# A change to a kernel

A Trainium2 kernel in raw Bass. Each change is traced through the code before it is run; then its result is given, and at the end why.

## The inputs

From the reference program:

~~~python
D_MODEL = 1024
BATCH = 1
SEQ = 256
DEPTH = 2
D_MIX = D_MODEL
HEAD_DIM = 64
M_WIDTH = D_MIX // 2
M_HEAD_DIM = 128
M_HEADS = M_WIDTH // M_HEAD_DIM
M_CHUNK = 64
CONV_W = 4
B_WIDTH = D_MIX // 4
B_HEADS = B_WIDTH // HEAD_DIM
MOBA_BLOCK = 256
MOBA_TOPK = 3
N_WIDTH = D_MIX // 4
N_HEADS = N_WIDTH // HEAD_DIM
CMP_LEN = 32
CMP_STRIDE = 16
CMP_HIDDEN = 128
SEL_BLOCK = 64
SEL_TOPK = 16
WINDOW = 512
Q_BLOCK = 64
D_FF = 4 * D_MODEL
ROPE_THETA = 500000.0
ROT_DIM = HEAD_DIM // 4
NORM_EPS = 1e-6
NEG = -1e30
BIG = 1e9
SPLITS = ((M_WIDTH,) * 4 + (M_HEADS, M_HEADS)
          + (B_WIDTH,) * 3
          + (N_WIDTH,) + (HEAD_DIM,) * 6
          + (3 * N_HEADS,))
D_IN = sum(SPLITS)
SPLIT_POINTS = tuple(int(v) for v in np.cumsum(SPLITS)[:-1])
GRID_W = 64
CTX_LEN = 256
N_MIXERS = 2
N_HEADS_2 = 8
N_KV_HEADS = 2
HEAD_DIM_2 = D_MODEL // N_HEADS_2
KV_REP = N_HEADS_2 // N_KV_HEADS
QKV_DIM = (N_HEADS_2 + 2 * N_KV_HEADS) * HEAD_DIM_2
Q_BLOCK_2 = 128
N_MOD = 6
def setup_inputs(seed=0):
    out = dict(first_inputs(seed))
    for name, value in second_inputs(seed + 1).items():
        if name != "x":
            out[name + "_2"] = value
    return out
def setup_inputs(seed=0):
    import zlib
    import numpy as np
    out = dict(_drawn_inputs(seed))
    spreads = {}
    factors = {'m_norm': 5.06,
     'moba_qk_norm': 8.0,
     'nsa_q_norm': 8.0,
     'nsa_k_norm': 8.0,
     'cmp_pe': 8.0,
     'norm_mix': 3.067,
     'ctx_2': 4.45,
     'norm1_gain_2': 8.0,
     'norm2_gain_2': 8.0,
     'q_norm_gain_2': 8.0,
     'k_norm_gain_2': 8.0,
     'attn_sinks_2': 8.0}
    for name, (base, spread) in spreads.items():
        noise = np.random.default_rng([zlib.crc32(name.encode()), seed]).standard_normal(out[name].shape)
        drawn = base * np.exp(spread * noise) if base else spread * noise
        out[name] = __import__('jax').numpy.asarray(drawn.astype(out[name].dtype))
    for name, factor in factors.items():
        out[name] = (out[name] * factor).astype(out[name].dtype)
    return out
~~~

## The kernel

This version passes the check below. Parts that the changes do not touch are left out, as marked.

~~~python
from contextlib import ExitStack
import numpy as np
import concourse.bass as bass
from concourse import mybir
P = 128
F32 = mybir.dt.float32
U32 = mybir.dt.uint32
ALU = mybir.AluOpType
ACT = mybir.ActivationFunctionType
AX = mybir.AxisListType.X
D = 1024
KT = D // P
S = 256
NT = S // P
DEPTH = 2
# ... lines 16 to 18 left out
MW, MH, MD = 512, 4, 128
HD = 64
NG = 22
# ... lines 22 to 27 left out
CMP_H = 128
H2, KV2, HD2 = 8, 2, 128
# ... lines 30 to 35 stand in the diff
    parts = {}
    i = np.arange(P)
# ... lines 38 to 49 left out
    half = HD2 // 2
# ... lines 51 to 59 left out
    sel = np.zeros((P, 4, P))
    for h in range(4):
        sel[h, h] = 1.0
# ... lines 63 to 65 left out
    at = 0
# ... lines 67 to 71 left out
class Lane:
    def __init__(self, sem):
        self.sem, self.n, self.steps, self.seen = sem, 0, [], {}
    def waits(self, after):
        need = {}
        todo = list(after)
        while todo:
            a = todo.pop()
            if a is None:
                continue
            if isinstance(a, list):
                todo += a
                continue
            sem, v = a
            key = id(sem)
            if self.seen.get(key, 0) < v and (key not in need or need[key][1] < v):
                need[key] = (sem, v)
        for key, (_, v) in need.items():
            self.seen[key] = v
        return list(need.values())
    def do(self, fn, *after):
        self.n += 1
        self.steps.append((fn, self.waits(after), self.sem, 1))
        return (self.sem, self.n)
    def dma(self, count, out, in_, *after, scattered=False):
        count.n += 16
        self.steps.append((lambda e: e.dma_start(out, in_, allow_slow_non_contiguous=scattered), self.waits(after), count.sem, 16))
        return (count.sem, count.n)
    def play(self, e):
        for fn, waits, sem, by in self.steps:
# ... lines 102 to 107 stand in the diff
class Turns:
    def __init__(self, bufs):
        self.bufs, self.free, self.i = bufs, [[] for _ in bufs], 0
    def take(self):
        i = self.i % len(self.bufs)
        self.i += 1
        free, self.free[i] = self.free[i], None
        assert free is not None, "a buffer is taken before its last reader is known"
        return i, self.bufs[i], free
    def done(self, i, *counts):
        self.free[i] = list(counts)
# ... lines 119 to 125 stand in the diff
    def sem(self):
        self.used += 1
        return self.sems[self.used - 1]
    def count(self):
        return Count(self.sem())
    def play_pool(self, e):
        self.pool.play(e)
        if self.soft:
            for c in self.soft:
                e.wait_ge(c.sem, c.n)
            e.dma_reset()
    def run(self):
        with self.nc.Block() as block:
            block.sync(lambda e: self.sp.play(e))
            block.scalar(lambda e: self.act.play(e))
            block.vector(lambda e: self.dve.play(e))
            block.gpsimd(self.play_pool)
            block.tensor(lambda e: self.pe.play(e))
        self.nc.all_engine_barrier(sems_to_clear=range(self.sems[0].num, self.sems[self.used - 1].num + 1))
class Stream:
    def __init__(self, st, ring, plan):
        self.st, self.ring, self.plan = st, ring, plan
        self.counts = [st.count() for _ in ring]
        self.short = st.count()
        if any(len(p) > 2 for p in plan):
            st.soft.append(self.short)
        self.loaded, self.asked, self.at = [], 0, 0
        for _ in ring:
            self.load()
# ... lines 155 to 166 left out
    def take(self):
        self.at += 1
        return self.loaded[self.at - 1]
    def done(self, *counts):
        self.load(*counts)
def mm_group(pairs):
    def fn(e):
        last = None
        for out, terms in pairs:
# ... lines 176 to 181 stand in the diff
        last = None
# ... lines 183 to 188 stand in the diff
        return lambda e: e.tensor_scalar(out, a, s1, None, op0)
    return lambda e: e.tensor_scalar(out, a, s1, s2, op0, op1)
def tt(out, a, b, op):
    return lambda e: e.tensor_tensor(out, a, b, op)
def stt(out, a, s, b, op0, op1):
    return lambda e: e.scalar_tensor_tensor(out=out, in0=a, scalar=s, in1=b, op0=op0, op1=op1)
# ... lines 195 to 198 left out
def cp(out, a):
    return lambda e: e.tensor_copy(out, a)
def af(out, a, func, bias=None, scale=1.0, acc=None):
    def fn(e):
        kw = {} if acc is None else {"accum_out": acc}
        if bias is not None:
            kw["bias"] = bias
        return e.activation(out, a, func, scale=scale, **kw)
    return fn
def flat(ap, pattern, **kw):
    return ap.rearrange(pattern, **kw)
def wide(ap, shape, *axes):
    for a in axes:
# ... lines 212 to 221 stand in the diff
def sigmoid_of(st, out, a, *after):
    t = st.dve.do(ts(out, a, -EXP_MAX, None, ALU.max), *after)
# ... lines 224 to 226 left out
def first_block(st, sb, A, C, x, ring, l):
    pe, dve, act, pool, sp = st.pe, st.dve, st.act, st.pool, st.sp
    at = lambda name: A[name][bass.DynSlice(l, 1)]
    ident = C("ident")
    chunk = lambda w, c0, n: (lambda slot: slot[:, 0:KT * n].rearrange("p (k n) -> p k n", k=KT),
                              w.rearrange("o (k p) n -> p (o k) n", p=P)[:, :, c0:c0 + n])
    w_in, w_out, w1, w2 = at("w_in"), at("w_out"), at("w_ff1"), at("w_ff2")
    nat_w = [(NAT0 - 8, 476), (NAT0 - 8 + 476, 476), (NAT0 - 8 + 952, NAT + 8 - 952)]
    plan = [chunk(w_in, 0, 512), chunk(w_in, 512, 512), chunk(w_in, 1024, 512), chunk(w_in, 1536, 512)]
# ... lines 236 to 243 left out
    hT = sb["hT"]
# ... lines 245 to 250 left out
    QN = arena[:, 0:3072].rearrange("p (t s d) -> p t s d", t=NT, d=HD)
    QT = arena[:, 3072:6144].rearrange("p (s n) -> p s n", n=S)
# ... lines 253 to 263 left out
    par = st.count()
# ... lines 265 to 278 left out
    cols = sb["cols"]
    i, ps, free = st.ps.take()
# ... lines 281 to 289 left out
        ss, rs = sm(NT), sm(NT)
        a = [act.do(af(hn[:, t, :], x[:, t, :], ACT.Square, acc=ss[:, t:t + 1]), *after) for t in range(NT)]
        r = rms_scale(st, rs, ss, D, NT, C("m05")[:, 0:NT], a)
        ready = []
# ... lines 294 to 305 left out
        w, landed = ws.take()
        last = []
        for half in range(2):
# ... lines 309 to 324 left out
    def natural(out, w, landed, c0, n, off=0):
        i, ps, free = st.ps.take()
# ... lines 327 to 329 left out
    w, landed = ws.take()
    i, ps, t = natural(None, w, landed, 0, MW)
# ... lines 332 to 335 left out
    w, landed = ws.take()
    i, ps, t = natural(None, w, landed, 0, MW)
# ... lines 338 to 343 left out
    w, landed = ws.take()
    gi, gps, free = st.ps.take()
    gates = pe.do(mm_group([(gps[0:MH, 0, g * S:(g + 1) * S], [(w[:, k, g * MH:(g + 1) * MH], hT[:, k, :]) for k in range(KT)])
                            for g in range(2)]), landed, ready_h, free)
    i, ps, t = natural(None, w, landed, 8, 468)
# ... lines 349 to 353 left out
        w, landed = ws.take()
        n = nat_w[c + 1][1]
        i, ps, t = natural(None, w, landed, 0, n)
# ... lines 357 to 373 left out
    i, ps, free = st.ps.take()
# ... lines 375 to 381 left out
    bi, bps, free = st.ps.take()
    sel = C("sel").rearrange("p (h m) -> p h m", h=4)
# ... lines 384 to 406 left out
        i, ps, free = st.ps.take()
# ... lines 408 to 422 left out
    scr = sq[:, 0:NT * MW].rearrange("p (t n) -> p t n", t=NT)
# ... lines 424 to 433 left out
    rs = sm(NT * NG)
# ... lines 435 to 461 left out
    have_QT = []
    for q in range(6):
        i, ps, free = st.ps.take()
# ... lines 465 to 471 left out
        for half in range(2):
# ... lines 473 to 477 left out
    w, landed = ws.take()
    i, ps, free = st.ps.take()
# ... lines 480 to 488 left out
    i, ps, free = st.ps.take()
# ... lines 490 to 501 left out
    i, ps, free = st.ps.take()
# ... lines 503 to 507 left out
    i, ps, free = st.ps.take()
# ... lines 509 to 527 left out
    i, ps, free = st.ps.take()
# ... lines 529 to 532 left out
    i, ps, free = st.ps.take()
# ... lines 534 to 542 left out
    bufs = Turns([attn[:, 0:3072], attn[:, 3072:6144]])
    bufs.free = [[roped, mixed[0], hidden], [roped, mixed[0], hidden]]
# ... lines 545 to 585 left out
    ready = []
    for t in range(NT):
        i, ps, free = st.ps.take()
# ... lines 589 to 596 left out
        w, landed = ws.take()
        i, ps, t = natural(None, w, landed, 0, 512)
        ws.done(t)
        xv = x[:, :, c * 512:(c + 1) * 512]
        added = dve.do(tt(xv, xv, ps[:, :, :], ALU.add), t, ready)
# ... lines 602 to 606 left out
        w, landed = ws.take()
        i, ps, free = st.ps.take()
# ... lines 609 to 618 left out
    acc = (p0, p1)
    for c in range(8):
        w, landed = ws.take()
        def fn(e, c=c, w=w):
            for f in range(4):
                for t in range(NT):
                    for half in range(2):
# ... lines 626 to 631 stand in the diff
        xv = x[:, tl, :].rearrange("p (b n) -> p b n", b=2)
        fin = dve.do(tt(xv, xv, acc[tl][:, :, :], ALU.add), t)
    return fin
def in_turn(steps, width):
    waiting, running = list(steps), []
    while waiting or running:
        while waiting and len(running) < width:
            running.append(waiting.pop(0))
        for g in list(running):
            try:
# ... lines 642 to 657 stand in the diff
        used[0] += n
        return small[:, used[0] - n:used[0]]
    par = st.count()
    crow, gains, qkg, sub, sink = sb["crow"], sb["gains"], sb["qkg"], sb["sub"], sb["sink"]
# ... lines 662 to 668 left out
    have = act.dma(par, sub[:, 0:2, :], A["peer_sub_keys_2"][layer].rearrange("a k d -> k a d"))
    bias = Turns([(b, st.count()) for b in (sb["brow"][:, j, :] for j in range(3))])
    ws = Stream(st, sb["ring"], plan)
    i, ps, free = st.ps.take()
# ... lines 673 to 676 left out
    have_sub = dve.do(cp(sub[:, 2:4, :].rearrange("p a n -> p (a n)"), ps[:, 0, P:3 * P]), t)
    st.ps.done(i, have_sub)
    sg = sm(16)
# ... lines 680 to 687 stand in the diff
            b = act.dma(count, brow, A["ada_b_2"][layer:layer + 1, (first + c) * 512:(first + c + 1) * 512].to_broadcast([2, 512]), bfree, *after)
# ... lines 689 to 718 stand in the diff
    def transpose_H(g, *after):
        i, ps, free = st.ps.take()
# ... lines 721 to 724 left out
    def project(w, landed, tiles, after):
        i, ps, free = st.ps.take()
        t = pe.do(mm_group([(ps[:, j, :], [(hT[:, k, g * P:(g + 1) * P], w[:, k, :]) for k in range(KT)])
# ... lines 728 to 740 stand in the diff
            st.ps.done(i, e)
            have_Y.append(e)
# ... lines 743 to 755 stand in the diff
        if h0 == 0:
            t = dve.do(ts(r, r, HD2 ** -0.5, None, ALU.mult), t)
        for j, g in enumerate(tiles):
            y = Y[:, g, h0 * HD2:(h0 + nh) * HD2].rearrange("p (h d) -> p h d", d=HD2)
            a = dve.do(tt(y, y, wide(r[:, j * nh:(j + 1) * nh], [P, nh, HD2], 2), ALU.mult), t)
            a = dve.do(tt(y, y, qkg[:, gain:gain + 1, :].to_broadcast([P, nh, HD2]), ALU.mult), a, have)
# ... lines 762 to 768 stand in the diff
            tab = lambda name: wide(C(name)[:, g * 64 + a * 32:g * 64 + a * 32 + 32], [P, 10, 32], 1)
# ... lines 770 to 773 left out
            v = dve.do(tt(ta[3], y2, tab("cos2"), ALU.mult))
# ... lines 775 to 790 stand in the diff
    stat = sm(12)
    done = {g: [] for g in q_tiles}
# ... lines 793 to 796 left out
        mx, den, ex = (stat[:, 4 * j + a:4 * j + a + 1] for a in range(3))
        i, ps, free = st.ps.take()
        a = pe.do(mm_group([(ps[:, 0, 0:nk], [(QT[:, h, g * P:(g + 1) * P], QT[:, H2 + h // 4, lo:4 * P])])]), have_QT, free)
        src = ps[:, 0, 0:nk]
# ... lines 801 to 817 left out
        i, ps, free = st.ps.take()
# ... lines 819 to 822 left out
        i, ps, free = st.ps.take()
# ... lines 824 to 831 left out
    ready = [transpose_H(g, done[g]) for g in q_tiles]
    prod = Turns([bufs[:, 0:1024].rearrange("p (t n) -> p t n", t=2), bufs[:, 1024:2048].rearrange("p (t n) -> p t n", t=2)])
    all_done = [x_ for g in q_tiles for x_ in done[g]]
    prod.free = [all_done, all_done]
    res = []
    for c in range(2):
        w, landed = ws.take()
        for g in q_tiles[::2]:
# ... lines 840 to 847 left out
            prod.done(bi, e)
# ... lines 849 to 858 stand in the diff
        w, landed = ws.take()
# ... lines 860 to 903 stand in the diff
ALL = 1 << 20
class LoopLane(Lane):
    def waits(self, after):
        flatten, todo = [], list(after)
        while todo:
            a = todo.pop(0)
            if isinstance(a, list):
                todo = a + todo
            elif a is not None:
                flatten.append(a)
        best = {}
        for a in flatten:
            key = (id(a[0]), len(a) == 3)
            if self.seen.get(key, 0) < a[1] and (key not in best or best[key][1] < a[1]):
                best[key] = a
        now = {key[0] for key in [*self.seen, *best] if not key[1]}
        best = {key: a for key, a in best.items() if not (key[1] and key[0] in now)}
        for key, a in best.items():
            self.seen[key] = a[1]
        return list(best.values())
    def play_turn(self, e, f, per_turn, go):
        for fn, waits, sem, by in self.steps:
# ... lines 926 to 929 left out
            for w, v in zip(waits, values):
                e.wait_ge(w[0], v)
            fn(e).then_inc(sem, by)
def weights(st, rt, g, *after):
    dve, act = st.dve, st.act
    dots, w, z1, z2 = rt["dots"], rt["w"], rt["z1"], rt["z2"]
    t = dve.do(tt(z1, dots, dots, ALU.mult), *after)
    t = dve.do(ts(z1, z1, GELU_C * 0.044715, GELU_C, ALU.mult, ALU.add), t)
    t = dve.do(tt(z1, z1, dots, ALU.mult), t)
    t = dve.do(ts(z1, z1, -EXP_MAX, None, ALU.max), t)
    t = act.do(af(z2, z1, ACT.Exp, scale=-1.0), t)
    t = dve.do(ts(z2, z2, 1.0, None, ALU.add), t)
    t = dve.do(lambda e: e.reciprocal(z2, z2), t)
    t = dve.do(tt(w, dots, z2, ALU.mult), t)
    return dve.do(tt(w, w, g, ALU.mult), t)
def gather_row(ring_slot, tab, idx, k, layer):
    return lambda e: e.indirect_dma_start(out=ring_slot, out_offset=None, in_=tab,
                                          in_offset=bass.IndirectOffsetOnAxis(ap=idx[:, k:k + 1], axis=0),
# ... lines 948 to 953 stand in the diff
    made = routing(st, rt, C, SC[:, 0, :], None, rt["idx"][:, 0, :], rt["g"][:, 0, :])
    for k in range(TOPK):
# ... lines 956 to 958 left out
        st.pool.steps.append((gather_row(ring[:, k, :], u_tab, rt["idx"][:, 0, :], k, layer), st.pool.waits([made]), c.sem, 16))
    last = (st.dve.sem, st.dve.n)
    st.dve.do(lambda e: e.memset(sb["psum"][:, 0:2, :], 0.0))
    routing(st, rt, C, SC[:, 1, :], last, rt["idx"][:, 1, :], rt["g"][:, 1, :])
    for k in range(TOPK):
        st.dve.do(dot_with(ring[:, k, :], lambda: sb["H"][:, 0, :], rt["dots"][:, k:k + 1]), (st.soft[k].sem, 16))
def experts(nc, st, sb, A, C, layer, tiles):
    rt, ring, H, PO, SC = sb["rt"], sb["gring"], sb["H"], sb["PO"], sb["SC"]
    u_tab, v_tab = (A[n].rearrange("l e d -> (l e) d") for n in ("peer_u_2", "peer_v_2"))
    st.dve, st.act, st.pe, st.pool = (LoopLane(x.sem) for x in (st.dve, st.act, st.pe, st.pool))
    dve, act, pe, pool = st.dve, st.act, st.pe, st.pool
    go = st.sem()
    NS = TOPK // 2
    u_slot, v_slot = [ring[:, j, :] for j in range(NS)], [ring[:, NS + j, :] for j in range(NS)]
    u_in, v_in = [st.count() for _ in range(NS)], [st.count() for _ in range(NS)]
    acc = sb["psum"][:, 0:2, :]
# ... lines 975 to 977 left out
    def add(k):
        def fn(e):
            for half in range(2):
                last = e.matmul(acc[:, half, :], rt["diag"][:, k, :], v_slot[k % NS][:, half * 512:(half + 1) * 512],
                                start=(k == 0), stop=(k == TOPK - 1))
            return last
        return fn
    size = {}
    for part in range(2):
# ... lines 987 to 989 left out
            before = lambda lane, n: (lane.sem, ALL, "before") if n is None else (lane.sem, size[id(lane)] + n, "before")
# ... lines 991 to 993 left out
        idx, g, v_idx = rt["idx"][:, part, :], rt["g"][:, part, :], rt["v_idx"][:, part, :]
        next_idx = rt["idx"][:, 1 - part, :]
        kept = dve.do(cp(v_idx, idx), before(dve, None))
# ... lines 997 to 1002 left out
        made = routing(st, rt, C, rt["scores"], staged, idx, g)
# ... lines 1004 to 1007 left out
            dve.do(dot_with(u_slot[k % NS], (lambda q: lambda: at_tile(H, q))(tile), rt["dots"][:, k:k + 1]),
                   have_w, (u_in[k % NS].sem, 32 * part + 16 * (k // NS) + 16))
# ... lines 1010 to 1023 left out
    def play(lane):
        def fn(e):
# ... lines 1026 to 1035 left out
            if lane is dve:
                total = per_turn[id(pe.sem)][0] * (tiles * PH // 2 + 1)
                e.wait_ge(pe.sem, total)
                e.wait_ge(dve.sem, per_turn[id(dve.sem)][0] * (tiles * PH // 2 + 1))
                e.tensor_tensor(as_acc(PO[:, tiles - 1, :]), as_acc(PO[:, tiles - 1, :]), acc, ALU.add).then_inc(dve.sem, 1)
            if lane is pool:
                for s in u_in + v_in:
                    e.wait_ge(s.sem, s.n * tiles * (PH // 2))
                e.dma_reset()
        return fn
    with nc.Block() as block:
        block.scalar(play(act))
        block.vector(play(dve))
# ... lines 1049 to 1054 stand in the diff
        sems = [ctx.enter_context(nc.semaphore(f"count{i}")) for i in range(44)]
        psum = ctx.enter_context(nc.psum_tensor("psum", [P, 8, 512], F32))
        consts = mem("consts", [P, CONSTS.shape[1]])
        C = lambda name: consts[:, CONST_COLS[name][0]:CONST_COLS[name][0] + CONST_COLS[name][1]]
        x = mem("x", [P, NT, D])
        st = Stage(nc, sems, psum)
        c = st.count()
        st.sp.dma(c, consts[:, :], A["consts"])
# ... lines 1063 to 1068 stand in the diff
            for name, shape in (("hn", [P, NT, D]), ("hT", [P, KT, S]), ("arena", [P, 8192]), ("N", [P, NT, NAT]), ("sq", [P, NT * NG * HD]),
                                ("attn", [P, 6144]), ("small", [P, 640]), ("pe_rows", [32, P]), ("g6", [P, 6, HD]),
# ... lines 1071 to 1079 stand in the diff
            c = st.count()
            t = st.sp.dma(c, out.rearrange("o (t p) d -> p (o t) d", p=P), x[:, :, :])
            st.sp.do(lambda e: e.nop(), t)
# ... lines 1083 to 1137 stand in the diff
                    break
            st = Stage(nc, sems, psum)
# ... lines 1140 to 1154 left out
    A = {name: nc.dram_tensor(f"in_{name}", a.shape, F32, kind="ExternalInput").ap() for name, a in arrays.items()}
# ... lines 1156 to 1159 left out
~~~

## The check

Each version is built for the chip and then run in the instruction-level simulator with its race detector on. The run must end, and the outputs must be finite and agree with the reference within bounds. A version can fail by a data race, a semaphore race, a deadlock, NaN or inf, wrong values, a read of memory that it has not written, or a refusal by the build. The simulator fills memory that was never written with NaN and refuses most reads of bytes that still belong to an earlier tile.

## Change 1, to the kernel above

~~~diff
--- before.py
+++ after.py
@@ -30,6 +30,7 @@
 N_MOD = 6
 PH, TOPK, NK = 8, 16, 128
 NE = NK * NK
+COLUMN_US, STEP_US = 4 / 2400, 0.7
 GELU_C = 2.0 * float(np.sqrt(2.0 / np.pi))
 CONST_COLS = {}
 def constant_table():
@@ -102,6 +103,20 @@
             for s, v in waits:
                 e.wait_ge(s, v)
             fn(e).then_inc(sem, by)
+class PacedLane(Lane):
+    def __init__(self, sem):
+        super().__init__(sem)
+        self.beside, self.rate, self.due = None, 0.0, 0.0
+    def do(self, fn, *after):
+        done = super().do(fn, *after)
+        self.due += self.rate * (fn.us + STEP_US)
+        while self.beside is not None and self.due >= 1.0:
+            self.due -= 1.0
+            try:
+                next(self.beside)
+            except StopIteration:
+                self.beside = None
+        return done
 class Count:
     def __init__(self, sem):
         self.sem, self.n = sem, 0
@@ -119,7 +134,7 @@
 class Stage:
     def __init__(self, nc, sems, psum):
         self.nc, self.sems, self.used = nc, sems, 0
-        self.pe, self.dve, self.act = Lane(self.sem()), Lane(self.sem()), Lane(self.sem())
+        self.pe, self.dve, self.act = PacedLane(self.sem()), Lane(self.sem()), Lane(self.sem())
         self.pool, self.sp = Lane(self.sem()), Lane(self.sem())
         self.soft = []
         self.ps = Turns([psum[:, 2 * i:2 * i + 2, :] for i in range(4)])
@@ -176,6 +191,7 @@
             for i, (a, b) in enumerate(terms):
                 last = e.matmul(out, a, b, start=(i == 0), stop=(i == len(terms) - 1))
         return last
+    fn.us = sum(len(terms) * int(np.prod(terms[0][1].shape[1:])) for _, terms in pairs) * COLUMN_US
     return fn
 def turned(items, ident):
     def fn(e):
@@ -183,6 +199,7 @@
         for out, a in items:
             last = e.transpose(out, a, ident[0:a.shape[0], 0:a.shape[0]])
         return last
+    fn.us = len(items) * P * COLUMN_US
     return fn
 def ts(out, a, s1, s2, op0, op1=None):
     if op1 is None:
@@ -212,10 +229,10 @@
         ap = ap.unsqueeze(a)
     return ap.to_broadcast(shape)
 class Memory:
-    def __init__(self, nc, ctx):
-        self.nc, self.ctx = nc, ctx
+    def __init__(self, nc, ctx, prefix=""):
+        self.nc, self.ctx, self.prefix = nc, ctx, prefix
     def __call__(self, name, shape, dt=F32):
-        return self.ctx.enter_context(self.nc.sbuf_tensor(f"sb_{name}", shape, dt))
+        return self.ctx.enter_context(self.nc.sbuf_tensor(f"sb_{self.prefix}{name}", shape, dt))
 def rms_scale(st, out, ss, width, n, m05, *after):
     a = st.dve.do(ts(out, ss, 1.0 / width, EPS, ALU.mult, ALU.add), *after)
     return st.pool.do(tt(out, out, m05, ALU.pow), a)
@@ -626,6 +643,7 @@
                         last = e.matmul(acc[t][:, half, :], uT[:, 4 * c + f, t * P:(t + 1) * P], w[:, f, half * 512:(half + 1) * 512],
                                         start=(c == 0 and f == 0), stop=(c == 7 and f == 3))
             return last
+        fn.us = 4 * NT * D * COLUMN_US
         t = pe.do(fn, squared[c], landed, f0, f1)
         ws.done(t)
     for tl in range(NT):
@@ -642,16 +660,18 @@
                 next(g)
             except StopIteration:
                 running.remove(g)
-def attention_block(st, sb, A, C, xs, layer):
+def attention_block(st, sb, A, C, xs, kept, layer, part):
     pe, dve, act, pool, sp = st.pe, st.dve, st.act, st.pool, st.sp
-    last = layer == DEPTH - 1
+    context, latents, last = part == "context", part == "latents", part == "last"
     ident, sel = C("ident"), C("sel").rearrange("p (h m) -> p h m", h=4)
     chunk = lambda w, c: (lambda slot: slot[:, :].rearrange("p (k n) -> p k n", k=KT),
                           w.rearrange("(k p) n -> p k n", p=P)[:, :, c * 512:(c + 1) * 512])
     ada, wqkv, wo, wq = A["ada_w_2"][layer], A["w_qkv_2"][layer], A["w_o_2"][layer], A["peer_w_q_2"][layer]
-    plan = [chunk(ada, c) for c in range(6)] + [chunk(wqkv, c) for c in range(3)] + [chunk(wo, c) for c in range(2)]
-    plan += [chunk(ada, c) for c in range(6, 12)] + [chunk(wq, c) for c in range(4)]
-    q_tiles = [0, 1] if last else [0, 1, 2, 3]
+    ada_chunks = [chunk(ada, c) for c in range(12)] if not latents else []
+    plan = ada_chunks[:6] + [chunk(wqkv, c) for c in range(3)] + [chunk(wo, c) for c in range(2)]
+    plan += ada_chunks[6:] + [chunk(wq, c) for c in range(4)]
+    q_tiles = [2, 3] if context else [0, 1]
+    h_tiles = [0, 1, 2, 3] if last else q_tiles
     mod, H, hT, Y, QT, bufs, small = sb["mod"], sb["H"], sb["hT2"], sb["Y"], sb["QT2"], sb["bufs"], sb["small2"]
     used = [0]
     def sm(n):
@@ -680,8 +700,17 @@
     t = sigmoid_of(st, sg, cT, e)
     have_c = dve.do(tt(cT, cT, sg, ALU.mult), t)
     c_of = cT.rearrange("p (v k) -> p v k", v=2)
-    mrows = Turns([sb["mrow"][:, j, :] for j in range(2)])
-    def modulation(first, norm_gain, *after):
+    mrows = Turns([(sb["mrow"][:, j, :], st.count()) for j in range(2)])
+    spill = st.count()
+    spilled, kv_spilled = None, None
+    def modulation(first, norm_gain, kinds, *after):
+        nonlocal spilled
+        if latents:
+            for j in range(3):
+                t = act.dma(par, mod[:, 0, j, :], kept["mod"][0:1, first // 2 + j, :].to_broadcast([P, D]), *after)
+            made.append(dve.do(stt(mod[:, 0, 1, :], mod[:, 0, 1, :], 1.0, gains[:, norm_gain, :], ALU.add, ALU.mult), t, have))
+            made.append(t)
+            return
         for c in range(6):
             w, landed = ws.take()
             bi, (brow, count), bfree = bias.take()
@@ -689,30 +718,32 @@
             i, ps, free = st.ps.take()
             t = pe.do(mm_group([(ps[0:2, 0, :], [(c_of[:, :, k], w[:, k, :]) for k in range(KT)])]), landed, have_c, free)
             ws.done(t)
-            mi, mrow, mfree = mrows.take()
+            mi, (mrow, kept_count), mfree = mrows.take()
             e = dve.do(tt(mrow, ps[0:2, 0, :], brow, ALU.add), t, b, mfree, *after)
             st.ps.done(i, e)
             bias.done(bi, e)
             i, ps, free = st.ps.take()
-            t = pe.do(mm_group([(ps[:, v, :], [(sel[0:2, v, :], mrow)]) for v in range(2)]), e, free)
-            mrows.done(mi, t)
+            t = pe.do(mm_group([(ps[:, v, :], [(sel[0:2, v, :], mrow)]) for v in kinds]), e, free)
+            if context:
+                spilled = act.dma(kept_count, kept["mod"][:, (first + c) // 2, (c % 2) * 512:(c % 2 + 1) * 512], mrow, e)
+            mrows.done(mi, t, spilled)
             dst = mod[:, :, c // 2, (c % 2) * 512:(c % 2 + 1) * 512]
             if c // 2 == 1:
-                for v in range(2):
+                for v in kinds:
                     e = dve.do(stt(dst[:, v, :], ps[:, v, :], 1.0, gains[:, norm_gain, (c % 2) * 512:(c % 2 + 1) * 512], ALU.add, ALU.mult), t, have, *after)
                 made.append(e)
             else:
-                e = act.do(af(dst, ps[:, :, :], ACT.Copy), t, *after)
+                e = act.do(af(dst[:, kinds[0]:kinds[-1] + 1, :], ps[:, kinds[0]:kinds[-1] + 1, :], ACT.Copy), t, *after)
                 made.append(e)
             st.ps.done(i, e)
     def norm_modulate(tiles, *after):
         ss, rs = sm(4), sm(4)
-        a = [act.do(af(H[:, g, :], xs[g], ACT.Square, acc=ss[:, g:g + 1]), *after) for g in tiles]
+        a = [act.do(af(H[:, g, :], xs[g], ACT.Square, acc=ss[:, j:j + 1]), *after) for j, g in enumerate(tiles)]
         n = len(tiles)
         r = rms_scale(st, rs[:, 0:n], ss[:, 0:n], D, n, C("m05")[:, 0:n], a)
         ready = []
-        for g in tiles:
-            t = dve.do(stt(H[:, g, :], xs[g], rs[:, g:g + 1], mod[:, g // 2, 1, :], ALU.mult, ALU.mult), r, made)
+        for j, g in enumerate(tiles):
+            t = dve.do(stt(H[:, g, :], xs[g], rs[:, j:j + 1], mod[:, g // 2, 1, :], ALU.mult, ALU.mult), r, made)
             t = dve.do(tt(H[:, g, :], H[:, g, :], mod[:, g // 2, 0, :], ALU.add), t)
             ready.append(transpose_H(g, t))
         return ready
@@ -728,13 +759,25 @@
                             for j, g in enumerate(tiles)]), landed, after, free)
         return i, ps, t
     made = []
-    modulation(0, 0)
-    ready = norm_modulate([0, 1, 2, 3])
+    joined = None
+    if latents:
+        back = st.count()
+        for src, dst in ((kept["xc"], sb["xc"][:, :, :]), (kept["PO"], H[:, 2:4, :])):
+            act.dma(back, dst, src.rearrange("t p n -> p t n"))
+        t = act.dma(back, mod[:, 1, 2, :], kept["mod"][1:2, 5, :].to_broadcast([P, D]))
+        act.dma(back, QT[:, H2:H2 + KV2, 2 * P:4 * P], kept["kT"].rearrange("p (h n) -> p h n", h=KV2))
+        have_kv = act.dma(back, Y[:, 2:4, (H2 + KV2) * HD2:(H2 + 2 * KV2) * HD2], kept["v"].rearrange("p (t n) -> p t n", t=2))
+        for j in range(2):
+            t = dve.do(tt(H[:, 2 + j, :], H[:, 2 + j, :], mod[:, 1, 2, :], ALU.mult), t, have_kv)
+            joined = dve.do(tt(xs[2 + j], xs[2 + j], H[:, 2 + j, :], ALU.add), t)
+    modulation(0, 0, [1] if context else [0, 1])
+    rows_spilled = [(count.sem, count.n) for _, count in mrows.bufs if context]
+    ready = norm_modulate(h_tiles)
     have_Y = []
     for c in range(3):
         w, landed = ws.take()
         for g in (0, 2):
-            if g not in q_tiles and c < 2:
+            if g not in (q_tiles if c < 2 else h_tiles):
                 continue
             i, ps, t = project(w, landed, (g, g + 1), ready)
             e = act.do(af(Y[:, g:g + 2, c * 512:(c + 1) * 512], ps[:, :, :], ACT.Copy), t)
@@ -743,13 +786,13 @@
         ws.done(t)
     rs = sm(40)
     nq = len(q_tiles)
-    parts = [(0, H2, q_tiles, 0, rs[:, 0:8 * nq]), (H2, KV2, [0, 1, 2, 3], 1, rs[:, 32:40])]
+    parts = [(0, H2, q_tiles, 0, rs[:, 0:8 * nq]), (H2, KV2, h_tiles, 1, rs[:, 32:32 + 2 * len(h_tiles)])]
     normed = []
     for h0, nh, tiles, gain, r in parts:
         for j, g in enumerate(tiles):
             y = Y[:, g, h0 * HD2:(h0 + nh) * HD2]
             scr = QT[:, :].rearrange("p h n -> p (h n)")[:, 0:nh * HD2]
-            t = dve.do(tt(scr, y, y, ALU.mult), have_Y, normed)
+            t = dve.do(tt(scr, y, y, ALU.mult), have_Y, normed, rows_spilled)
             t = dve.do(red(r[:, j * nh:(j + 1) * nh], scr.rearrange("p (h d) -> p h d", d=HD2), ALU.add), t)
             normed = [t]
         t = rms_scale(st, r, r, HD2, len(tiles) * nh, C("m05")[:, 0:len(tiles) * nh], t)
@@ -762,7 +805,7 @@
             normed.append(a)
     tmp = bufs[:, 0:2560].rearrange("p (j h a d) -> p j h a d", j=4, h=10, a=2)
     u = None
-    for g in (0, 1):
+    for g in (0, 1) if not context else ():
         y = Y[:, g, 0:10 * HD2].rearrange("p (h a b d) -> p h a b d", h=10, a=2, b=2)
         for a in range(2):
             y1, y2 = y[:, :, a, 0, :], y[:, :, a, 1, :]
@@ -775,16 +818,19 @@
             dve.do(tt(y1, ta[0], ta[1], ALU.subtract), v)
             w_ = dve.do(tt(y2, ta[2], ta[3], ALU.add))
         u = w_
-    have_QT = []
+    have_QT = [have_kv] if latents else []
     for hp in range(5):
-        tiles = q_tiles if hp < 4 else [0, 1, 2, 3]
-        n = len(tiles) * P
+        tiles = q_tiles if hp < 4 else h_tiles
+        cols = slice(tiles[0] * P, (tiles[-1] + 1) * P)
         i, ps, free = st.ps.take()
         t = pe.do(turned([(ps[:, j, g * P:(g + 1) * P], Y[:, g, (2 * hp + j) * HD2:(2 * hp + j + 1) * HD2]) for j in range(2) for g in tiles], ident),
                   u, normed, free)
-        t = act.do(af(QT[:, 2 * hp:2 * hp + 2, 0:n], ps[:, :, 0:n], ACT.Copy), t, normed)
+        t = act.do(af(QT[:, 2 * hp:2 * hp + 2, cols], ps[:, :, cols], ACT.Copy), t, normed, rows_spilled)
         st.ps.done(i, t)
         have_QT.append(t)
+    if context:
+        act.dma(spill, kept["kT"].rearrange("p (h n) -> p h n", h=KV2), QT[:, H2:H2 + KV2, 2 * P:4 * P], t)
+        kv_spilled = act.dma(spill, kept["v"].rearrange("p (t n) -> p t n", t=2), Y[:, 2:4, (H2 + KV2) * HD2:(H2 + 2 * KV2) * HD2], have_Y)
     pbufs = Turns([(bufs[:, 1536 * j:1536 * j + 512], bufs[:, 1536 * j + 512:1536 * j + 1024], bufs[:, 1536 * j + 1024:1536 * j + 1536], j) for j in range(2)]
                   + [(sb["bufs3"][:, 0:512], sb["bufs3"][:, 512:1024], sb["bufs3"][:, 1024:1536], 2)])
     pbufs.free = [[u], [u], []]
@@ -849,10 +895,10 @@
             res.append(e)
         ws.done(t)
     made = []
-    modulation(6, 1, res)
+    modulation(6, 1, [1] if context else [0], res, joined)
     ready = norm_modulate(q_tiles, res)
     SC = sb["SC"]
-    n = len(q_tiles) * P
+    n, first = len(q_tiles) * P, q_tiles[0]
     qb = Turns([sb["bufs3"][:, 0:512], sb["bufs3"][:, 512:1024], sb["bufs3"][:, 1024:1536]])
     qb.free = [all_done] * 3
     for c in range(4):
@@ -860,44 +906,66 @@
         for b in range(4):
             blk = 4 * c + b
             i, ps, free = st.ps.take()
-            t = pe.do(mm_group([(ps[:, 0, 0:n], [(w[:, k, b * P:(b + 1) * P], hT[:, k, 0:n]) for k in range(KT)])]), landed, ready, free)
+            t = pe.do(mm_group([(ps[:, 0, 0:n], [(w[:, k, b * P:(b + 1) * P], hT[:, k, first * P:first * P + n]) for k in range(KT)])]), landed, ready, free)
             bi, buf, bfree = qb.take()
             e = act.do(af(buf[:, 0:n], ps[:, 0, 0:n], ACT.Copy), t, bfree)
-            s_ = pe.do(mm_group([(ps[:, 1, g * P:(g + 1) * P], [(buf[:, g * P:(g + 1) * P], sub[:, 2 + blk % 2, :])]) for g in q_tiles]), e, have_sub)
+            s_ = pe.do(mm_group([(ps[:, 1, j * P:(j + 1) * P], [(buf[:, j * P:(j + 1) * P], sub[:, 2 + blk % 2, :])]) for j in range(len(q_tiles))]), e, have_sub)
             qb.done(bi, s_)
-            f = dve.do(cp(SC[:, 0:len(q_tiles) * PH, :].rearrange("p (g h) n -> p g h n", h=PH)[:, :, blk // 2, (blk % 2) * P:(blk % 2 + 1) * P],
-                          ps[:, 1, 0:n].rearrange("p (g n) -> p g n", n=P)), s_, have_QT, all_done)
+            f = dve.do(cp(SC[:, :, :].rearrange("p (g h) n -> p g h n", h=PH)[:, :, blk // 2, (blk % 2) * P:(blk % 2 + 1) * P],
+                          ps[:, 1, 0:n].rearrange("p (g n) -> p g n", n=P)), s_, have_QT, all_done, kv_spilled)
             st.ps.done(i, e, f)
         ws.done(t)
-    dve.do(lambda e: e.memset(sb["PO"][:, :, :], 0.0), all_done)
-def routing(queue, rt, C, scores, after, idx, g):
+    if not context:
+        dve.do(lambda e: e.memset(sb["PO"][:, :, :], 0.0), all_done)
+        return
+    mods_spilled = [(count.sem, count.n) for _, count in mrows.bufs]
+    for name, src in (("H", H[:, 2:4, :]), ("xc", sb["xc"][:, :, :]), ("SC", SC[:, :, :].rearrange("p (g h) n -> p g (h n)", h=PH))):
+        t = sp.dma(spill, kept[name].rearrange("t p n -> p t n"), src, f, ready, res)
+    sp.do(lambda e: e.nop(), t, mods_spilled)
+def routing(*arguments):
+    steps = routing_steps(*arguments)
+    while True:
+        try:
+            next(steps)
+        except StopIteration as end:
+            return end.value
+def routing_steps(queue, rt, C, scores, after, idx, g):
     dve, act = queue.dve, queue.act
     v, ix, cand, cand2, tv, tp, abu, abf, ixf, eq, pick = (rt[n] for n in ("v", "ix", "cand", "cand2", "tv", "tp", "abu", "abf", "ixf", "eq", "pick"))
     def top16(vals, idxs, a, b, t):
         x = dve.do(lambda e: e.max(vals[:, 0:8], a), t)
+        yield
         dve.do(lambda e: e.max_index(idxs[:, 0:8], vals[:, 0:8], a), x)
+        yield
         x = dve.do(lambda e: e.match_replace(b, vals[:, 0:8], a, -3.0e38), x)
+        yield
         x = dve.do(lambda e: e.max(vals[:, 8:16], b), x)
+        yield
         return dve.do(lambda e: e.max_index(idxs[:, 8:16], vals[:, 8:16], b), x)
     t = after
     for half in range(2):
-        t = top16(v[:, half, :], ix[:, half, :], scores[:, half * NK:(half + 1) * NK], cand2[:, 0:NK], t)
+        t = yield from top16(v[:, half, :], ix[:, half, :], scores[:, half * NK:(half + 1) * NK], cand2[:, 0:NK], t)
     copied = t
     sums = cand[:, :].rearrange("p (a b) -> p a b", a=TOPK)
     t = dve.do(tt(sums, wide(v[:, 0, :], [P, TOPK, TOPK], 2), wide(v[:, 1, :], [P, TOPK, TOPK], 1), ALU.add), t)
-    t = top16(tv, tp, cand, cand2, t)
+    yield
+    t = yield from top16(tv, tp, cand, cand2, t)
+    yield
     m = dve.do(ts(rt["nm"], tv[:, 0:1], -1.0, None, ALU.mult), t)
     ex = act.do(af(rt["ex"], tv, ACT.Exp, bias=rt["nm"], acc=rt["z"]), m)
     dve.do(lambda e: e.tensor_scalar(abu[:, 0, :], tp, 4, None, ALU.logical_shift_right), t)
     t = dve.do(lambda e: e.tensor_scalar(abu[:, 1, :], tp, TOPK - 1, None, ALU.bitwise_and), t)
+    yield
     t = dve.do(cp(abf, abu), t)
     t2 = dve.do(cp(ixf, ix), copied)
     iota = C("iota")
     for half in range(2):
         q = dve.do(tt(eq[:, half], wide(abf[:, half, :], [P, TOPK, TOPK], 2), wide(iota, [P, TOPK, TOPK], 1), ALU.is_equal), t)
+        yield
         q = dve.do(tt(eq[:, half], eq[:, half], wide(ixf[:, half, :], [P, TOPK, TOPK], 1), ALU.mult), q, t2)
     t = dve.do(red(pick.rearrange("p a k -> p (a k)"), eq.rearrange("p a k j -> p (a k) j"), ALU.add), q)
     made = dve.do(stt(idx, pick[:, 0, :], float(NK), pick[:, 1, :], ALU.mult, ALU.add), t)
+    yield
     r = dve.do(lambda e: e.reciprocal(rt["z"], rt["z"]), ex)
     dve.do(ts(g, rt["ex"], rt["z"], None, ALU.mult), r)
     return made
@@ -948,6 +1016,65 @@
                                           element_offset=layer * NE * D)
 def dot_with(slot, h, out):
     return lambda e: e.scalar_tensor_tensor(out=slot, in0=slot, scalar=1.0, in1=h(), op0=ALU.mult, op1=ALU.mult, accum_out=out)
+def context_experts(st, ex, A, C, kept, l):
+    dve, act, pool, sp, rt = st.dve, st.act, st.pool, st.sp, ex["rt"]
+    H, PO, SC = ex["H"], ex["PO"], ex["SC"].rearrange("p (h n) -> p h n", h=PH)
+    u_tab, v_tab = (A[n].rearrange("l e d -> (l e) d") for n in ("peer_u_2", "peer_v_2"))
+    slots = Turns([(ring, st.count()) for ring in ex["ring"]])
+    st.soft += [c for _, c in slots.bufs]
+    par = st.count()
+    at = lambda name: kept[name][bass.DynSlice(l, 1)].rearrange("o p n -> (o p) n")
+    act.dma(par, H, at("H"))
+    have = act.dma(par, SC, at("SC"))
+    cleared = dve.do(lambda e: e.memset(PO, 0.0))
+    idx, g = (lambda f: rt["idx"][:, f % 3, :]), (lambda f: rt["g"][:, f % 3, :])
+    routed, weighed, added = {}, {}, [cleared]
+    waiting = []
+    def gather(tab, f, k, use):
+        i, (buf, count), free = slots.take()
+        count.n += 16
+        pool.steps.append((gather_row(buf, tab, idx(f), k, 0), pool.waits([routed[f], free]), count.sem, 16))
+        landed = (count.sem, count.n)
+        waiting.append(lambda: slots.done(i, use(buf, k, landed)))
+        while len(waiting) > len(slots.bufs) - 3:
+            waiting.pop(0)()
+    def dot(buf, k, landed):
+        return dve.do(dot_with(buf, lambda: H, rt["dots"][:, k:k + 1]), landed, have)
+    def add(f):
+        def fn(buf, k, landed):
+            added[0] = dve.do(stt(PO, buf, rt["w"][:, k:k + 1], PO, ALU.mult, ALU.add), landed, weighed[f], added[0])
+            return added[0]
+        return fn
+    def weigh(f):
+        weighed[f] = weights(st, rt, g(f), (dve.sem, dve.n))
+    for f in range(2):
+        routed[f] = yield from routing_steps(st, rt, C, SC[:, f, :], have, idx(f), g(f))
+    for k in range(TOPK):
+        gather(u_tab, 0, k, dot)
+        yield
+    waiting.append(lambda: weigh(0))
+    for f in range(PH):
+        steps = routing_steps(st, rt, C, SC[:, f + 2, :], have, idx(f + 2), g(f + 2)) if f + 2 < PH else iter(())
+        for k in range(TOPK):
+            if f + 1 < PH:
+                gather(u_tab, f + 1, k, dot)
+                yield
+            gather(v_tab, f, k, add(f))
+            for _ in range(3 if TOPK // 2 <= k < TOPK - 1 else 1 << 10 if k == TOPK - 1 else 0):
+                try:
+                    next(steps)
+                except StopIteration as end:
+                    if end.value is not None:
+                        routed[f + 2] = end.value
+                    break
+            yield
+        if f + 1 < PH:
+            waiting.append(lambda f=f: weigh(f + 1))
+    for use in waiting:
+        use()
+    out = st.count()
+    t = sp.dma(out, at("PO"), PO, (dve.sem, dve.n))
+    sp.do(lambda e: e.nop(), t)
 def first_head(st, sb, A, C, layer):
     rt, ring, SC = sb["rt"], sb["gring"], sb["SC"]
     u_tab = A["peer_u_2"].rearrange("l e d -> (l e) d")
@@ -1049,6 +1176,47 @@
         block.gpsimd(play(pool))
         block.tensor(play(pe))
     nc.all_engine_barrier(sems_to_clear=range(st.sems[0].num, st.sems[st.used - 1].num + 1))
+ROUTE = (("v", 32), ("ix", 32), ("cand", 256), ("cand2", 256), ("tv", 16), ("tp", 16), ("abu", 32), ("abf", 32), ("ixf", 32), ("eq", 512), ("pick", 32),
+         ("nm", 1), ("z", 1), ("ex", 16), ("idx", 48), ("g", 48), ("dots", 16), ("w", 16), ("z1", 16), ("z2", 16))
+ROUTE_COLS = sum(n for _, n in ROUTE)
+GATHERS_PER_US = 0.62
+def routing_buffers(buf):
+    rt, at = {}, 0
+    for name, n in ROUTE:
+        rt[name] = buf[:, at:at + n]
+        at += n
+    for name in ("v", "ix", "abu", "abf", "ixf", "pick", "idx", "g"):
+        rt[name] = rt[name].rearrange("p (a k) -> p a k", k=TOPK)
+    rt["eq"] = rt["eq"].rearrange("p (a k j) -> p a k j", a=2, j=TOPK)
+    for name in ("ix", "tp", "abu", "idx"):
+        rt[name] = rt[name].bitcast(U32)
+    return rt
+def second_block_memory(mem, x, psum):
+    sb = {"psum": psum}
+    for name, shape in (("mod", [P, 2, 3, D]), ("H", [P, 4, D]), ("gring", [P, TOPK, D]), ("scores", [P, 11264]),
+                        ("work", [P, 4608]), ("xc", [P, NT, D]), ("small2", [P, 128]), ("gains", [P, 2, D]),
+                        ("crow", [8, 2, P]), ("qkg", [P, 2, HD2]), ("sub", [P, 4, P]), ("sink", [P, H2])):
+        sb[name] = mem(name, shape)
+    gflat = flat(sb["gring"][:, :, :], "p k n -> p (k n)")
+    sb["ring"] = [gflat[:, 4096 * i:4096 * (i + 1)] for i in range(3)]
+    sb["hT2"] = gflat[:, 12288:16384].rearrange("p (k n) -> p k n", k=KT)
+    big, work = sb["scores"], sb["work"]
+    sb["Y"] = big[:, 0:6144].rearrange("p (g n) -> p g n", g=4)
+    sb["QT2"] = big[:, 6144:11264].rearrange("p (h n) -> p h n", h=10)
+    at = NT * PH * 2 * NK
+    sb["SC"] = big[:, 0:at].rearrange("p (f n) -> p f n", n=2 * NK)
+    routes = big[:, at:at + ROUTE_COLS + 2 * NK + 2 * TOPK]
+    at = 11264 - 2560
+    sb["brow"] = big[0:2, at:at + 1536].rearrange("p (j n) -> p j n", j=3)
+    sb["mrow"] = big[0:2, at + 1536:at + 2560].rearrange("p (j n) -> p j n", j=2)
+    sb["bufs"], sb["bufs3"] = work[:, 0:3072], work[:, 3072:4608]
+    sb["PO"] = work[:, 0:2 * D].rearrange("p (g n) -> p g n", g=NT)
+    rt = routing_buffers(routes)
+    rt["diag"] = flat(sb["gains"][:, :, :], "p a n -> p (a n)").rearrange("p (k n) -> p k n", k=TOPK)
+    rt["scores"] = routes[:, ROUTE_COLS:ROUTE_COLS + 2 * NK]
+    rt["v_idx"] = routes[:, ROUTE_COLS + 2 * NK:].rearrange("p (a k) -> p a k", a=2).bitcast(U32)
+    sb["rt"] = rt
+    return sb, [x[:, 0, :], x[:, 1, :], sb["xc"][:, 0, :], sb["xc"][:, 1, :]]
 def build(nc, A, out, upto=99):
     with ExitStack() as ctx:
         mem = Memory(nc, ctx)
@@ -1063,6 +1231,19 @@
         t = st.sp.dma(c, x[:, :, :], A["x"].rearrange("o (t p) d -> p (o t) d", p=P))
         st.sp.do(lambda e: e.nop(), t)
         st.run()
+        kept = {name: nc.dram_tensor(f"kept_{name}", shape, F32).ap() for name, shape in (
+            ("mod", (2, N_MOD, D)), ("kT", (P, KV2 * S)), ("v", (P, 2 * KV2 * HD2)), ("H", (2, P, D)), ("xc", (2, P, D)),
+            ("SC", (2, P, PH * 2 * NK)), ("PO", (2, P, D)))}
+        with ExitStack() as block_memory:
+            sb, xs = second_block_memory(Memory(nc, block_memory, "c_"), x, psum)
+            st = Stage(nc, sems, psum)
+            c = st.count()
+            t = st.sp.dma(c, sb["xc"][:, :, :], A["ctx_2"].rearrange("o (t p) d -> p (o t) d", p=P))
+            st.sp.do(lambda e: e.nop(), t)
+            st.run()
+            st = Stage(nc, sems, psum)
+            attention_block(st, sb, A, C, xs, kept, 0, "context")
+            st.run()
         with ExitStack() as block_memory:
             m1 = Memory(nc, block_memory)
             sb = {}
@@ -1071,9 +1252,15 @@
                                 ("cw2", [P, 2, HD]), ("cols", [P, KT, 8]), ("kv", [16, 4 * HD])):
                 sb[name] = m1(name, shape)
             ring = [m1(f"ring{i}", [P, 4096]) for i in range(2)]
+            ex = {name: m1(f"ex_{name}", [P, n])[:, :] for name, n in (("H", D), ("PO", D), ("SC", PH * 2 * NK))}
+            ex["ring"] = [m1(f"ex_ring{i}", [P, D])[:, :] for i in range(8)]
+            ex["rt"] = routing_buffers(m1("ex_route", [P, ROUTE_COLS]))
             with nc.Fori(0, DEPTH) as l:
                 st = Stage(nc, sems, psum)
+                st.pe.beside, st.pe.rate = context_experts(st, ex, A, C, kept, l), GATHERS_PER_US
                 first_block(st, sb, A, C, x, ring, l)
+                for _ in st.pe.beside or ():
+                    pass
                 st.run()
         if upto == 1:
             st = Stage(nc, sems, psum)
@@ -1083,55 +1270,20 @@
             st.run()
             return
         with ExitStack() as block_memory:
-            m2 = Memory(nc, block_memory)
-            sb = {"psum": psum}
-            for name, shape in (("mod", [P, 2, 3, D]), ("H", [P, 4, D]), ("gring", [P, TOPK, D]), ("scores", [P, 11264]),
-                                ("work", [P, 4608]), ("xc", [P, NT, D]), ("small2", [P, 128]), ("gains", [P, 2, D]),
-                                ("crow", [8, 2, P]), ("qkg", [P, 2, HD2]), ("sub", [P, 4, P]), ("sink", [P, H2])):
-                sb[name] = m2(name, shape)
-            gflat = flat(sb["gring"][:, :, :], "p k n -> p (k n)")
-            sb["ring"] = [gflat[:, 4096 * i:4096 * (i + 1)] for i in range(3)]
-            sb["hT2"] = gflat[:, 12288:16384].rearrange("p (k n) -> p k n", k=KT)
-            big, work = sb["scores"], sb["work"]
-            sb["Y"] = big[:, 0:6144].rearrange("p (g n) -> p g n", g=4)
-            sb["QT2"] = big[:, 6144:11264].rearrange("p (h n) -> p h n", h=10)
-            at = 4 * PH * 2 * NK
-            sb["SC"] = big[:, 0:at].rearrange("p (f n) -> p f n", n=2 * NK)
-            sb["brow"] = big[0:2, at:at + 1536].rearrange("p (j n) -> p j n", j=3)
-            sb["mrow"] = big[0:2, at + 1536:at + 2560].rearrange("p (j n) -> p j n", j=2)
-            sb["bufs"], sb["bufs3"] = work[:, 0:3072], work[:, 3072:4608]
-            sb["PO"] = work[:, 0:4096].rearrange("p (g n) -> p g n", g=4)
-            rt = {"diag": flat(sb["gains"][:, :, :], "p a n -> p (a n)").rearrange("p (k n) -> p k n", k=TOPK)}
-            for name, n in (("scores", 256), ("v", 32), ("ix", 32), ("cand", 256), ("cand2", 256), ("tv", 16), ("tp", 16), ("abu", 32), ("abf", 32),
-                            ("ixf", 32), ("eq", 512), ("pick", 32), ("nm", 1), ("z", 1), ("ex", 16), ("idx", 32), ("v_idx", 32), ("g", 32), ("dots", 16), ("w", 16), ("z1", 16), ("z2", 16)):
-                rt[name] = big[:, at:at + n]
-                at += n
-            for name in ("v", "ix", "abu", "abf", "ixf", "pick", "idx", "v_idx", "g"):
-                rt[name] = rt[name].rearrange("p (a k) -> p a k", a=2)
-            rt["eq"] = rt["eq"].rearrange("p (a k j) -> p a k j", a=2, j=TOPK)
-            for name in ("ix", "tp", "abu", "idx", "v_idx"):
-                rt[name] = rt[name].bitcast(U32)
-            sb["rt"] = rt
-            xs = [x[:, 0, :], x[:, 1, :], sb["xc"][:, 0, :], sb["xc"][:, 1, :]]
-            st = Stage(nc, sems, psum)
-            c = st.count()
-            t = st.sp.dma(c, sb["xc"][:, :, :], A["ctx_2"].rearrange("o (t p) d -> p (o t) d", p=P))
-            st.sp.do(lambda e: e.nop(), t)
-            st.run()
+            sb, xs = second_block_memory(Memory(nc, block_memory, "l_"), x, psum)
             for layer in range(DEPTH):
-                tiles = 2 if layer == DEPTH - 1 else 4
                 st = Stage(nc, sems, psum)
-                attention_block(st, sb, A, C, xs, layer)
+                attention_block(st, sb, A, C, xs, kept, layer, "last" if layer == DEPTH - 1 else "latents")
                 st.run()
                 if upto == 2 + 2 * layer:
                     break
                 st = Stage(nc, sems, psum)
                 first_head(st, sb, A, C, layer)
                 st.run()
-                experts(nc, Stage(nc, sems, psum), sb, A, C, layer, tiles)
+                experts(nc, Stage(nc, sems, psum), sb, A, C, layer, NT)
                 st = Stage(nc, sems, psum)
-                for g in range(tiles):
-                    t = st.dve.do(tt(sb["PO"][:, g, :], sb["PO"][:, g, :], sb["mod"][:, g // 2, 2, :], ALU.mult))
+                for g in range(NT):
+                    t = st.dve.do(tt(sb["PO"][:, g, :], sb["PO"][:, g, :], sb["mod"][:, 0, 2, :], ALU.mult))
                     t = st.dve.do(tt(xs[g], xs[g], sb["PO"][:, g, :], ALU.add), t)
                 st.run()
                 if upto == 3 + 2 * layer:
~~~

### Trace

1. Hunks in order.
- `PacedLane` and `fn.us`: each recorded PE step may advance a generator beside it.
- `Memory` gains a prefix.
- `attention_block` gains `kept` and `part`. New semaphores are one per `mrow` buffer, `spill` and `back`. `modulation` gets `kinds`, a latents path that reads `kept["mod"]`, and a DMA out of `mrow` for the context.
- QKV, norms and `QT` use `q_tiles` and `h_tiles`; rope runs over tiles 0 and 1 and is left out for the context. K and V of the context are spilled to DRAM, and H, xc and SC are spilled at the end.
- `routing` becomes a generator. `context_experts` is new: 8 gather slots, 3 idx/g sets.
- `second_block_memory`: SC is at columns 0:4096, `routes` from 4096, `brow` at 8704:10240, `mrow` at 10240:11264, PO at `work` 0:2048.
- `build`: DRAM `kept_*`, a context stage, `ex_*` buffers, and later stages with two tiles.

2. Space of the first block, in fp32 columns. hn 2048, hT 2048, arena 8192, N 2*1420 = 2840 and sq 2816 give 17944. attn 6144, small 640, pe_rows 128, g6 384, cw2 128, cols 64, kv 256 bring 25688. The ring of 8192 gives 33880. `ex_H`, `ex_PO`, `ex_SC` are 4096, the 8 slots 8192, and `ROUTE_COLS` is 1426, so 47594. The second block holds 6144+4096+16384+11264+4608+2048+128+2048+256+256+512+8 = 47752. Both stand beside the same x and consts. The first is 158 columns smaller than a layout the passing code already places, so it fits.

3. Routing columns: 4096+1426+256+32 = 5810, below 8704. No overlap with `brow`. `small2` use printed is 16+4+4+40+12+4+4 = 84 of 128.

4. Semaphores: attention uses 5 lanes, 3 ring, short, par, 3 bias, 2 mrow, spill, back, about 17 of 44. The first block adds 8 slot counts, par and out, 10 in all; the printed ones make about 19. The unseen lines keep the exact total open, with a wide margin.

5. Can the generator deadlock the lanes? Every wait in `gather`, `dot` and `add` names a count already recorded, and each lane plays in recorded order. The total recording order is therefore a valid schedule. With 8 slots, `while len(waiting) > len(slots.bufs) - 3` leaves at most 5 uses pending, so `take` finds a known free list: gather 0 takes slot 0, gather 8 takes slot 0 after its use was popped at gather 5. Closed.

6. Does routing of head f+2 overwrite `idx((f+2) % 3)`, which is `idx((f-1) % 3)`, while a V gather of head f-1 reads it? Those steps begin at k = 8 of turn f. By then 16 further gathers have been recorded, so every f-1 use is popped and VectorE has waited for its landing. The end is the same for f = 5, which writes set 1 after the uses of head 4. `dots` of f+1 are appended after `weigh(f)`, and `w` is rewritten only after all adds of f. Ordered.

7. `back`: five DMAs, values 16 to 80. The first waiter names `t` (48) and `have_kv` (80), and `Lane.waits` keeps the larger, 80. No partial count is met. The `par` DMAs in latents follow the sigmoid on the ACT queue, whose input chain goes through the parameter loads as far as printed.

8. `mrow` in the first context modulation: `spilled = act.dma(kept_count, ...)` enters `mrows.done(mi, t, spilled)`, so a later write waits for it. `rows_spilled` holds both counts at 48 (three uses each), and the `QT` copies wait for them. This is needed since `QT` begins at column 6144 and covers `mrow`. That direction closes.

9. The opposite direction: does a write of `mrow` in `modulation(6, 1, ...)` wait for the spill that reads `QT`? The spill is `act.dma(spill, kept["kT"]..., QT[:, H2:H2 + KV2, 2 * P:4 * P], t)`. Head 8 at columns 256:512 is 6144+4096+256 = 10496 to 10752. Head 9 is 11008 to 11264. `mrow` 0 is 10240:10752 and `mrow` 1 is 10752:11264, on partitions 0 and 1. Both rows share bytes with the spill's source.

10. The waits of the write are: `dve.do(tt(mrow, ps[0:2, 0, :], brow, ALU.add), t, b, mfree, *after)`. Here `t` is a PE count, `b` the bias row's DMA, `mfree` the PE count and the earlier row's spill, and `*after` is `res, joined`, with `joined` None for the context. `res` comes from attention and output projection, which wait for `have_QT` (ACT copies), not for `spill`. The waits on it are `kv_spilled`, 32, in the SC copy and `t`, 80, in the last `sp` step, both recorded after this modulation. `kv_spilled` is a new name, so unchanged left-out lines cannot wait on it.

11. Could the bias DMA order it, being issued later from the same ACT queue? The Trainium skill, "DMA: Bandwidth & Descriptors", says completion is not FIFO per issuing engine and that the ordering an author has is the completion semaphore. The K spill raises only `spill`, and `b` counts another semaphore. So the DMA read of `QT` and the VectorE write of `mrow` have no direct wait between them. Attention lies between them in time, but does not itself make the transfer finish.

12. V spill: its source in `Y` 2:4 is columns 4352:4608 and 5888:6144, which SC (0:4096) does not meet; the SC copy waits for `kv_spilled` all the same. Nothing earlier rewrites `Y`. The final H, xc and SC spills wait for `f, ready, res`, and `sp` waits for 80 together with the row counts. Ordered.

13. Latents: `mod[:, 1, 2, :]` is read only by the join, and later modulation writes only `mod[:, 0]`. `have_QT` carries `have_kv` for the K and V that returned. Values agree: tile l of the context is processed in iteration l with layer 0 tables, and the gate is row 1, entry 5.

14. Weighing: no space, deadlock or value fault appears. The one open access is the K spill's read of `QT` columns 10496:11264 against the second modulation's `mrow` writes. It is structural, present on every schedule as a missing direct wait. The forecast is a data race reported in the context stage; the remaining doubt is whether the detector credits same-queue order through `b`.

Verdict before the run: it fails with a data race (chance of passing: 35 in 100).

### Result

The version passed the check.

## Why change 1 passed

A near version failed with a semaphore race:

~~~text
SemaphoreRace: DVE (I-385) waits for semaphore $113 count13 >= 16, which can be met by Activation (I-197) (incremented it to 16) and also by Activation (I-202) (incremented it to 32): on hardware the wait may pass after either.
~~~

From that version to this one (the hunks that bear on the fault; 3 others are left out):

~~~diff
--- before.py
+++ after.py
@@ -701,7 +701,7 @@
     have_c = dve.do(tt(cT, cT, sg, ALU.mult), t)
     c_of = cT.rearrange("p (v k) -> p v k", v=2)
-    mrows = Turns([sb["mrow"][:, j, :] for j in range(2)])
+    mrows = Turns([(sb["mrow"][:, j, :], st.count()) for j in range(2)])
     spill = st.count()
-    spilled = None
+    spilled, kv_spilled = None, None
     def modulation(first, norm_gain, kinds, *after):
         nonlocal spilled
@@ -719,5 +719,5 @@
             t = pe.do(mm_group([(ps[0:2, 0, :], [(c_of[:, :, k], w[:, k, :]) for k in range(KT)])]), landed, have_c, free)
             ws.done(t)
-            mi, mrow, mfree = mrows.take()
+            mi, (mrow, kept_count), mfree = mrows.take()
             e = dve.do(tt(mrow, ps[0:2, 0, :], brow, ALU.add), t, b, mfree, *after)
             st.ps.done(i, e)
@@ -726,5 +726,5 @@
             t = pe.do(mm_group([(ps[:, v, :], [(sel[0:2, v, :], mrow)]) for v in kinds]), e, free)
             if context:
-                spilled = act.dma(spill, kept["mod"][:, (first + c) // 2, (c % 2) * 512:(c % 2 + 1) * 512], mrow, e)
+                spilled = act.dma(kept_count, kept["mod"][:, (first + c) // 2, (c % 2) * 512:(c % 2 + 1) * 512], mrow, e)
             mrows.done(mi, t, spilled)
             dst = mod[:, :, c // 2, (c % 2) * 512:(c % 2 + 1) * 512]
@@ -772,4 +772,5 @@
             joined = dve.do(tt(xs[2 + j], xs[2 + j], H[:, 2 + j, :], ALU.add), t)
     modulation(0, 0, [1] if context else [0, 1])
+    rows_spilled = [(count.sem, count.n) for _, count in mrows.bufs if context]
     ready = norm_modulate(h_tiles)
     have_Y = []
@@ -792,5 +793,5 @@
             y = Y[:, g, h0 * HD2:(h0 + nh) * HD2]
             scr = QT[:, :].rearrange("p h n -> p (h n)")[:, 0:nh * HD2]
-            t = dve.do(tt(scr, y, y, ALU.mult), have_Y, normed)
+            t = dve.do(tt(scr, y, y, ALU.mult), have_Y, normed, rows_spilled)
             t = dve.do(red(r[:, j * nh:(j + 1) * nh], scr.rearrange("p (h d) -> p h d", d=HD2), ALU.add), t)
             normed = [t]
@@ -825,10 +826,10 @@
         t = pe.do(turned([(ps[:, j, g * P:(g + 1) * P], Y[:, g, (2 * hp + j) * HD2:(2 * hp + j + 1) * HD2]) for j in range(2) for g in tiles], ident),
                   u, normed, free)
-        t = act.do(af(QT[:, 2 * hp:2 * hp + 2, cols], ps[:, :, cols], ACT.Copy), t, normed)
+        t = act.do(af(QT[:, 2 * hp:2 * hp + 2, cols], ps[:, :, cols], ACT.Copy), t, normed, rows_spilled)
         st.ps.done(i, t)
         have_QT.append(t)
     if context:
         act.dma(spill, kept["kT"].rearrange("p (h n) -> p h n", h=KV2), QT[:, H2:H2 + KV2, 2 * P:4 * P], t)
-        spilled = act.dma(spill, kept["v"].rearrange("p (t n) -> p t n", t=2), Y[:, 2:4, (H2 + KV2) * HD2:(H2 + 2 * KV2) * HD2], have_Y)
+        kv_spilled = act.dma(spill, kept["v"].rearrange("p (t n) -> p t n", t=2), Y[:, 2:4, (H2 + KV2) * HD2:(H2 + 2 * KV2) * HD2], have_Y)
     pbufs = Turns([(bufs[:, 1536 * j:1536 * j + 512], bufs[:, 1536 * j + 512:1536 * j + 1024], bufs[:, 1536 * j + 1024:1536 * j + 1536], j) for j in range(2)]
                   + [(sb["bufs3"][:, 0:512], sb["bufs3"][:, 512:1024], sb["bufs3"][:, 1024:1536], 2)])
@@ -912,5 +913,5 @@
             qb.done(bi, s_)
             f = dve.do(cp(SC[:, :, :].rearrange("p (g h) n -> p g h n", h=PH)[:, :, blk // 2, (blk % 2) * P:(blk % 2 + 1) * P],
-                          ps[:, 1, 0:n].rearrange("p (g n) -> p g n", n=P)), s_, have_QT, all_done, spilled if c + b == 0 else None)
+                          ps[:, 1, 0:n].rearrange("p (g n) -> p g n", n=P)), s_, have_QT, all_done, kv_spilled)
             st.ps.done(i, e, f)
         ws.done(t)
@@ -918,7 +919,8 @@
         dve.do(lambda e: e.memset(sb["PO"][:, :, :], 0.0), all_done)
         return
+    mods_spilled = [(count.sem, count.n) for _, count in mrows.bufs]
     for name, src in (("H", H[:, 2:4, :]), ("xc", sb["xc"][:, :, :]), ("SC", SC[:, :, :].rearrange("p (g h) n -> p g (h n)", h=PH))):
         t = sp.dma(spill, kept[name].rearrange("t p n -> p t n"), src, f, ready, res)
-    sp.do(lambda e: e.nop(), t)
+    sp.do(lambda e: e.nop(), t, mods_spilled)
 def routing(*arguments):
     steps = routing_steps(*arguments)
~~~

The riskiest access is the reuse of `mrow` while a DMA still copies it out. Each row now has its own semaphore: `mrows = Turns([(sb["mrow"][:, j, :], st.count()) for j in range(2)])`, raised by `act.dma(kept_count, ...)`. The third row write waits for 16 on row 0's count. Row 0's next spill is issued only after that write, so no other increment can meet the wait.

In the near version both rows raised `spill`. Counting allocations (five lanes, `par`, three bias, four of `Stream`) puts `spill` at index 13, the message's count13. The only printed VectorE wait for 16 on `spill` is that third write, so DVE (I-385) is that write, with I-197 and I-202 the spills of rows 0 and 1. The Trainium skill, "DMA: Bandwidth & Descriptors", states the rule: one semaphore per in-flight slot.

`rows_spilled` (48 on each count) guards the `QT` writes over `mrow`, `mods_spilled` (96 each) the end. `kv_spilled` waits for 32, and the later `spill` DMAs wait for `f`, which follows it.

One overlap has no printed direct wait: the K spill's source and the second modulation's `mrow` writes. The check reported nothing there. Likely it credits the later bias DMA on the Activation queue, through `b`. The printed material does not confirm this.

The trace in hindsight. Steps 9 and 10 are right about the printed code; the forecast went wrong in how steps 11 and 14 weighed them. The overlap is counted correctly: 10496:10752 and 11008:11264 against `mrow` at 10240:11264. Step 14 merges the two ranges into one, 10496:11264, although the spill does not read 10752:11008. It also took the absence of a printed direct wait as a race the check must report, although `b` comes from a DMA issued on the same queue after the K spill. Nothing printed settles what the detector credits, so 35 was too low. On a chip, within one ring the bias DMA's write comes after the K spill's earlier reads, but nothing is ordered across engines. Attention in between makes harm improbable but is no edge; not run.

Step 8 reached the row guard, yet only checked that a later write waits. It did not ask whether another increment could meet the wait for 16. The single spill in flight per `kept_count`, through `mfree` and `e`, shows that it cannot. The sums in steps 2 and 4 and the rotation in steps 5 and 6 recount correctly.

To carry over. When rotating buffers are copied out by DMA, check that each increment of a buffer's completion count that a wait does not count is ordered after that wait, or after the increments it counts. Keep apart what the skill guarantees about DMA order and what the checker has been seen to report.
